# A change to a kernel

A Trainium2 kernel in raw Bass. Each change is traced through the code before it is run; then its result is given, and at the end why.

## The inputs

From the reference program:

~~~python
D_MODEL = 2048
BATCH = 1
SEQ = 256
DEPTH = 1
MEM_LEN = 256
HEAD_DIM = 64
A_WIDTH = 3 * D_MODEL // 8
A_HEADS = A_WIDTH // HEAD_DIM
A_PATTERNS = ((128, 1), (512, 4), (2048, 16))
B_WIDTH = D_MODEL // 4
B_HEADS = B_WIDTH // HEAD_DIM
BLOCK_Q = 128
C_HEADS = 4
C_VW = 3 * D_MODEL // 8
C_DV = C_VW // C_HEADS
C_DK = C_DV // 2
C_KW = C_HEADS * C_DK
C_GATE_RANK = 16
C_GATE_TAU = 16.0
C_CHUNK = 64
MIX_WIDTH = A_WIDTH + B_WIDTH + C_VW
PROJ_SPLITS = (A_WIDTH, A_WIDTH, A_WIDTH, B_WIDTH, B_WIDTH, B_WIDTH, B_HEADS, C_KW, C_KW, C_VW, C_VW, C_GATE_RANK)
PROJ_WIDTH = sum(PROJ_SPLITS)
CROSS_HEADS = 4
CROSS_DH = 128
CROSS_WIDTH = CROSS_HEADS * CROSS_DH
D_FF = ((8 * D_MODEL // 3 + 127) // 128) * 128
CONV_W = 3
REL_BUCKETS = 32
REL_MAX_DIST = 2048
EPS = 1e-6
NSA_HEADS = 8
NSA_KV_GROUPS = 2
NSA_HPG = NSA_HEADS // NSA_KV_GROUPS
NSA_HEAD_DIM = 128
NSA_WIDTH = NSA_HEADS * NSA_HEAD_DIM
NSA_KV_WIDTH = NSA_KV_GROUPS * NSA_HEAD_DIM
CMP_BLOCK = 32
def setup_inputs(seed=0):
    out = dict(first_inputs(seed))
    for name, value in second_inputs(seed + 1).items():
        if name != "x":
            out[name + "_2"] = value
    return out
def setup_inputs(seed=0):
    import zlib
    import numpy as np
    out = dict(_drawn_inputs(seed))
    spreads = {}
    factors = {'mem_norm': 6.445,
     'f_bias': 46.784,
     'c_gate_b': 3.023,
     'norm_cross': 8.0,
     'conv_b': 5.035,
     'ln1_w_2': 4.812,
     'cmp_pe_k_2': 116.183,
     'cmp_pe_v_2': 97.764,
     'gdn_norm_w_2': 22.223,
     'ln2_w_2': 13.176,
     'ln_f_w_2': 21.877,
     'norm_ffn': 3.702,
     'rel_table_2': 10.739,
     'cmp_w1_k_2': 2.686}
    for name, (base, spread) in spreads.items():
        noise = np.random.default_rng([zlib.crc32(name.encode()), seed]).standard_normal(out[name].shape)
        drawn = base * np.exp(spread * noise) if base else spread * noise
        out[name] = jnp.asarray(drawn.astype(out[name].dtype))
    for name, factor in factors.items():
        out[name] = (out[name] * factor).astype(out[name].dtype)
    return out
~~~

## The kernel

This version passes the check below. Parts that the changes do not touch are left out, as marked.

~~~python
import numpy as np
from contextlib import ExitStack
import concourse.bass as bass
from concourse import mybir
F32 = mybir.dt.float32
F32R = mybir.dt.float32r
ACT = mybir.ActivationFunctionType
ALU = mybir.AluOpType
AX = mybir.AxisListType
P = 128
S = 256
TT = S // P
D = 2048
KD = D // P
# ... lines 15 to 17 left out
CH = 512
# ... lines 19 to 21 left out
A_W, A_H, A_D = 768, 12, 64
B_W, B_H = 512, 8
# ... lines 24 to 31 left out
N_H, N_G, N_D = 8, 2, 128
N_CMP, CB, CSTR, CHID = 15, 32, 16, 256
G_H, G_D = 8, 128
FF2 = 8192
P2_KC, P2_VC, P2_Q, P2_KS, P2_KW, P2_VS, P2_VW = 0, 256, 512, 1536, 1792, 2048, 2304
P2_N = 2560
REL = 32
TOE = 384
# ... lines 40 to 44 left out
    four = [4] * 4
# ... lines 46 to 56 left out
def build(nc, t_in, out):
    ctx = ExitStack()
    with ctx:
        def sb(name, shape, dt=F32, c=ctx):
            return c.enter_context(nc.sbuf_tensor(name, shape, dt))
        def sem(name):
            return ctx.enter_context(nc.semaphore(name))
        pe_, act_, dve_ = nc.tensor, nc.scalar, nc.vector
# ... lines 65 to 71 left out
        ident = sb("ident", [P, P])
        tri = sb("tri", [P, TT, S])
        gains = sb("gains", [P, 6, KD])
# ... lines 75 to 78 left out
        wk = [ctx.enter_context(nc.psum_tensor(f"wk{i}", [P, 512], F32)) for i in range(6)]
# ... lines 80 to 82 left out
        toe2 = nc.dram_tensor("toe2_scratch", (P, N_H * TOE), F32, kind="Internal").ap()
# ... lines 84 to 88 left out
        evac = [sem("evac0"), sem("evac1")]
        at_end = {k: sem(f"{k}_stage") for k in ("pe", "act", "dve")}
        landed = {}
        stages = []
# ... lines 93 to 136 left out
            def load(self, e):
                def body(n, first):
                    for j in range(self.ipc):
                        i = self.b + n * self.ipc + j
                        if not (first and self.b + j < RAW):
                            e.wait_ge(lo_ready, (i - RAW + 1) * 2)
                        elif self.b == 0:
                            x_load(e, j)
                        e.dma_start(w_raw[:, (self.slot(n, j)) % RAW, 0:self.cols(j)],
                                    self.w[bass.ds(n * self.ipc + j, 1), :, 0:self.cols(j)].rearrange(
                                        "a p f -> p (a f)")).then_inc(raw_ready[self.slot(n, j) % RAW], 16)
                self.chunks(e, body)
# ... lines 149 to 262 left out
            def pe(self, e):
                def body(n, first):
                    for j in range(self.ipc):
                        self.pe_item(e, n, j, first)
                        if first and ("pe", j) in self.behind:
                            self.behind["pe", j](e)
                        if self.epi and j == 0 and not first:
                            self.epi.pe(e, n - 1)
                    if first and "pe" in self.after_first:
                        self.after_first["pe"](e)
                self.chunks(e, body)
                if self.epi and not self.epi_later:
                    self.epi.pe(e, self.n - 1)
# ... lines 276 to 285 left out
        def rows_to(dst, width=CH, f=ACT.Copy, norm=None):
            def ea(e, n):
                if norm:
                    e.wait_ge(scaled, norm.ready)
                act_.activation(dst[:, 0, bass.ds(n * width, width)], acc[0][:, 0:width], f,
                                scale=norm.inv(0) if norm else 1.0).then_inc(evac[0], 1)
            def ed(e, n, t):
                o = dst[:, t, bass.ds(n * width, width)]
                if norm:
                    dve_.tensor_scalar(o, acc[t][:, 0:width], norm.inv(t), None, ALU.mult).then_inc(evac[t], 1)
                else:
                    dve_.tensor_copy(o, acc[t][:, 0:width]).then_inc(evac[t], 1)
            return ea, ed
# ... lines 299 to 323 left out
        fenced = {k: sem(f"{k}_fence") for k in ("pe", "act", "dve")}
        fences = [0]
        class Together:
# ... lines 327 to 346 left out
            def pieces(self, k, e):
                walks = {}
                for q, i, p in self.order[k]:
                    w = self.work[i]
                    if p == 0:
                        for other in fenced:
                            if other != k and self.after.get(i):
                                e.wait_ge(fenced[other], max(self.through[other][d] for d in self.after[i]))
                        walks[i] = w.walk(k, e)
                    next(walks[i])
                    if p == w.parts - 1:
                        for _ in walks[i]:
                            pass
                        e.drain().then_inc(fenced[k], 1)
# ... lines 361 to 395 left out
        def to_lhs(src, n, hi, lo, kt0=0, gain=None):
# ... lines 397 to 399 left out
            def pe(e):
                for p in range(n // 2):
                    if p >= W:
                        e.wait_ge(turned_lo, base + p - W + 1)
                    for i in (2 * p, 2 * p + 1):
                        for t in range(TT):
                            c = (i % 2) * S + t * P
                            mm = pe_.matmul(wk[p % W][:, c:c + P], src(t, i), ident[:], start=True, stop=True,
                                            is_transpose=True)
                    mm.then_inc(turned, 1)
            def act(e):
                for p in range(n // 2):
# ... lines 412 to 416 left out
                    else:
                        for i in (2 * p, 2 * p + 1):
                            ins = act_.activation(hi[:, kt0 + i, :], b[:, (i % 2) * S:(i % 2 + 1) * S], ACT.Copy,
                                                  scale=gain[:, i:i + 1])
# ... lines 421 to 436 left out
        def turn(name, src, n, hi, lo, kt0=0):
            s = Steps(name, *to_lhs(src, n, hi, lo, kt0))
            s.unmet = True
            s.lhs_from = (turns[0] - n // 2, kt0)
            return s
# ... lines 442 to 448 stand in the diff
            B = len(banks)
            def pe(e):
# ... lines 451 to 458 stand in the diff
                                        start=True, stop=True, is_transpose=True)
                    mm.then_inc(tr_done, 1)
                    if i % per == per - 1 or i == len(pairs) - 1:
# ... lines 462 to 468 stand in the diff
                    act_.activation(dst, bank, ACT.Copy,
                                    scale=1.0 if scale is None else scale[i]).then_inc(tr_out, 1)
                    if i % per == per - 1 or i == len(pairs) - 1:
                        yield
            parts = -(-len(pairs) // per)
            if parts == 1:
                return (lambda e: list(pe(e))), (lambda e: list(act(e))), None, 1
            return pe, act, None, parts
# ... lines 477 to 500 left out
        class Along:
            def __init__(self, gemm, gain, junk, row=None, turns_=True, hi=h_hi, lo=h_lo, banks=(4, 5), block=None,
                         ready=None):
# ... lines 504 to 520 left out
            def out(self, e, c):
                for t in range(TT):
                    e.wait_ge(evac[t], self.gemm.c + c + 1)
# ... lines 524 to 543 left out
            def turn(self, e, c, pairs=None):
# ... lines 545 to 549 left out
                for p in pairs or (2 * c, 2 * c + 1):
                    if p >= B:
                        e.wait_ge(turned_lo, self.base + p - B + 1)
# ... lines 553 to 611 left out
        def norm_to_lhs(name, src, rows, hi, lo, gain, need=None):
# ... lines 613 to 616 left out
            def pe(e):
                if need:
                    need(e)
                tp(e)
# ... lines 621 to 635 left out
        s_max = sem("s_max")
# ... lines 637 to 656 left out
        def attention(name, units, L, PT, need=None, needs={}, pe_needs={}, v_need=None, scores_first=False):
# ... lines 658 to 805 left out
        def load(e, name, dst, src, after=None):
            if name not in landed:
                landed[name] = sem("in_" + name)
            if after is not None:
                for k in at_end:
                    e.wait_ge(at_end[k], after)
            e.dma_start(dst, src).then_inc(landed[name], 16)
        def got(e, name, loads=1):
            if name not in landed:
                landed[name] = sem("in_" + name)
            e.wait_ge(landed[name], 16 * loads)
        pool_steps = []
        def at(label):
            return [s.name for s in stages].index(label)
        def in_blocks(name, src, n, kt0, lhs_of, ready, each=1, banks=None):
# ... lines 821 to 825 left out
            def pe(e):
                for b in range(blocks):
                    ready(e, b)
                    for p in range(b * each, (b + 1) * each):
                        if p >= B:
                            e.wait_ge(turned_lo, base + p - B + 1)
                        for i in (2 * p, 2 * p + 1):
                            for t in range(TT):
                                c = (i % 2) * S + t * P
                                mm = pe_.matmul(banks[p % B][:, c:c + P], src(t, i), ident[:], start=True, stop=True,
                                                is_transpose=True)
                        mm.then_inc(turned, 1)
                    yield
                yield
# ... lines 840 to 928 left out
        def toe_pe(e):
            got(e, "toe_tables", 6)
            e.wait_ge(turned_lo, Mix.base + 4)
            for i in range(2):
                pe_.matmul(wk[2 + i][0:(A_H, N_H)[i], 0:TOE], trel[i], tw[i], start=True, stop=True).then_inc(toe_mm, 1)
        def toe_dve(e):
            got(e, "toe_tables", 6)
            for i in range(2):
                e.wait_ge(toe_mm, i + 1)
                dve_.tensor_tensor(tsum[i], wk[2 + i][0:(A_H, N_H)[i], 0:TOE], tadd[i], ALU.add).then_inc(toe_out, 1)
# ... lines 939 to 948 left out
            def f(e):
                got(e, f"x{c}")
                for p in (2 * c, 2 * c + 1):
                    if p >= len(wk):
                        e.wait_ge(turned_lo, Mix.base + p - len(wk) + 1)
                    for i in (2 * p, 2 * p + 1):
                        for t in range(TT):
                            o = (i % 2) * S + t * P
                            mm = pe_.matmul(wk[p % len(wk)][:, o:o + P], x[:, t, i * P:(i + 1) * P], ident[:],
                                            start=True, stop=True, is_transpose=True)
                    mm.then_inc(turned, 1)
            return f
        def mix_hi(c):
            def f(e):
                for p in (2 * c, 2 * c + 1):
                    e.wait_ge(turned, Mix.base + p + 1)
                    for i in (2 * p, 2 * p + 1):
                        ins = act_.activation(h_hi[:, i, :], wk[p % len(wk)][:, (i % 2) * S:(i % 2 + 1) * S], ACT.Copy,
                                              scale=gains[:, 0, i:i + 1])
                    ins.then_inc(turned_hi, 1)
            return f
        def mix_lo(c):
            def f(e):
                for p in (2 * c, 2 * c + 1):
                    e.wait_ge(turned_hi, Mix.base + p + 1)
                    for i in (2 * p, 2 * p + 1):
                        ins = dve_.scalar_tensor_tensor(
                            out=h_lo[:, i, :], in0=wk[p % len(wk)][:, (i % 2) * S:(i % 2 + 1) * S],
                            scalar=gains[:, 0, i:i + 1], in1=h_hi[:, i, :].bitcast(F32), op0=ALU.mult,
                            op1=ALU.subtract)
# ... lines 979 to 996 stand in the diff
        stages.append(Steps("start", start_pe, start_act, start_dve))
        stages[-1].unmet = True
        mix = Mix
        lhs = (h_hi, h_lo)
# ... lines 1001 to 1027 left out
        def chunk_out(e, g, n):
            for t in range(TT):
                e.wait_ge(evac[t], g.c + n + 1)
# ... lines 1031 to 1084 left out
        def small1_act(e):
# ... lines 1086 to 1093 left out
            e.wait_ge(scaled, mix.norm.ready)
# ... lines 1095 to 1141 left out
        def toeplitz(e, name, dst, table, heads, at_stage, some=None):
            if name not in landed:
                landed[name] = sem("in_" + name)
            for k in at_stage:
                e.wait_ge(*at_stage[k])
            for h in some or range(heads):
                for c0, w, off in ((0, P, 255), (P, S, 127)):
                    src = bass.AP(tensor=table.tensor, offset=h * TOE + off, ap=[[heads * TOE - 1, P], [1, w]])
                    e.dma_start(dst(h)[:, c0:c0 + w], src).then_inc(landed[name], 16)
# ... lines 1151 to 1399 left out
        wout_ac.lhs_wait = {0: lambda e: e.wait_ge(turned_lo, turn_oc.lhs_from[0] + 3),
                            1: lambda e: e.wait_ge(o_lo, att.lows + 10), 2: lambda e: e.wait_ge(o_lo, att.lows + A_H)}
        wout_b = Gemm("wout_b", (ob1_hi, ob1_lo), 0, None, b_ed)
        wout_b.lhs_wait = {0: lambda e: e.wait_ge(o_lo, att.lows + A_H + B_H)}
# ... lines 1404 to 1456 left out
        co.lhs_wait = {0: lambda e: e.wait_ge(o_lo, att_x.lows + X_H)}
# ... lines 1458 to 1460 left out
            def pe(e):
                for c, part in jobs:
                    if part == 0:
                        a.turn(e, c)
                    yield
# ... lines 1466 to 1485 left out
        works = [toe, mix_rest, small1, turn_c, gla, turn_oc, turn_a, turn_b, att, mem_steps,
                 along_steps(cross, [(c, part) for q, c, part in cross_jobs]), turn_xk, turn_xq, att_x,
                 along_steps(ffn, [(c, part) for q, c, part in ffn_jobs])]
# ... lines 1489 to 1540 left out
        class Hidden:
# ... lines 1542 to 1546 left out
            def pe(self, e, n):
                i = self.base + n
                for t in range(TT):
                    e.wait_ge(evac[t], self.chunk0 + n + 1)
# ... lines 1551 to 1564 left out
            def act(self, e, n, part):
                i, k = self.base + n, self.tiles
                if self.kind == "conv":
# ... lines 1568 to 1574 left out
                    else:
                        e.wait_ge(ep_conv, i + 1)
                        act_.activation(cv[:, 0:k, :], cv[:, 0:k, :], ACT.Silu).then_inc(ep_silu, 1)
# ... lines 1578 to 1614 left out
        def up(name, kind, kt0, ct0, tiles, f, width=CH, norm=None, first=False):
# ... lines 1616 to 1644 left out
        down_b = down("down_b", hidden, 2)
        up_t.hand_epilogue_to(down_b)
        ar.close()
        ar2 = ExitStack()
        oa_hi = sb("oa_hi", [P, 8, S], F32R, ar2)
        oa_lo = sb("oa_lo", [P, 8, S], F32R, ar2)
        sm = sb("sm", [P, 368], F32, ar2)
# ... lines 1652 to 1660 stand in the diff
        pt2 = lp2[:, 2 * TOE:].rearrange("p (a b) -> p a b", a=2)
        tt2f = tt2[:].rearrange("p a b -> p (a b)")
        final = Along(down_b, gains[:, 4, :], sq[:].rearrange("p a b -> p (a b)"), row_nf)
        ln1 = final
# ... lines 1665 to 1671 left out
        win2 = Gemm("win2", lhs, 0, *rows_to(p2, norm=ln1.norm))
        win2.lhs_from = final.lhs_from
# ... lines 1674 to 1679 left out
            def pe(e):
                for q, c, part in jobs:
                    if part == 1:
                        final.turn(e, c)
                    yield
# ... lines 1685 to 1706 left out
        def rescale_dve(e):
# ... lines 1708 to 1817 left out
            dve_.tensor_tensor(kdec_s, gend, grow, ALU.subtract).then_inc(s2_cp, 1)
            yield
# ... lines 1820 to 1833 stand in the diff
        w2c = p2[:, 0, 4 * TOE:2048].rearrange("p (k a c) -> p k a c", k=2, a=2)
        hc = p2[0:30, 1, 4 * TOE:2048].rearrange("p (k c) -> p k c", k=2)
        h_t = misc[:, 304:424].rearrange("p (k a c) -> p k a c", k=2, a=2)
# ... lines 1837 to 1846 stand in the diff
        f_sum, f_hi_s = sem("flat_sum"), sem("flat_hi")
        def flat_dve(e):
            got(e, "small2", 4)
# ... lines 1850 to 1871 left out
        def flat_act(e):
# ... lines 1873 to 1877 left out
            act_.activation(flat_hi[:, 2 * FW:2048], lp2[:, 1100:1100 + 2048 - 2 * FW], ACT.Copy)
# ... lines 1879 to 1896 stand in the diff
                    e.sem_inc(evac[0], 1)
                else:
# ... lines 1899 to 1915 stand in the diff
            e.wait_ge(c_act, 1)
# ... lines 1917 to 1934 stand in the diff
        def z_act(e, n):
            e.wait_ge(x_out, 16)
            z_ea(e, n)
# ... lines 1938 to 1951 stand in the diff
            v = (P2_VS, P2_VW)[i - 1] + g * P
            return Unit(q, tt2[:, (12, 14)[i - 1] + g, :], lambda kt: p2[:, kt, v:v + P], CAUSAL, N_D ** -0.5,
                        bias2(h), **kw)
        def bias2_there(e):
            e.wait_ge(landed["bias2"], 16 * 2 * N_H)
            seen = (P - CB) // CSTR + 1
            for k in range(TT):
                b = bias_c[:, k * 120:(k + 1) * 120].rearrange("p (h n) -> p h n", h=4)
                full = p2[:, k, 0:4 * TOE].rearrange("p (h c) -> p h c", h=4)
                dve_.tensor_copy(b[:, :, 0:seen], full[:, :, CB - 1:P:CSTR])
# ... lines 1962 to 2022 stand in the diff
                            ins.then_inc(v_done, 1)
                    if d < 3:
# ... lines 2025 to 2033 stand in the diff
            return a[:, t, c0:c0 + n * P].rearrange("p (h c) -> p h c", c=P)
        def per_head(v, n):
# ... lines 2036 to 2051 stand in the diff
            for t in range(TT):
                dve_.tensor_scalar(rtn[:, t * 16:t * 16 + 8], rtn[:, t * 16:t * 16 + 8], G_D ** -0.5, None, ALU.mult)
            e.drain()
# ... lines 2055 to 2069 stand in the diff
            be = sm[:, 320:336]
            dve_.tensor_tensor(be, beta, expg, ALU.mult)
            e.drain()
            for t in range(TT):
                dve_.tensor_tensor(heads_of(pg, t, 0, 8), heads_of(pg, t, 1024, 8),
                                   per_head(be[:, t * 8:t * 8 + 8], 8), ALU.mult)
# ... lines 2076 to 2082 stand in the diff
        def rates_pe(e):
            got(e, "lmask2")
# ... lines 2085 to 2091 stand in the diff
            "m_copied", "t", "t_copied", "scores_done")]
        def w4(i):
# ... lines 2094 to 2096 left out
        at_f = tg[:, 20:24, :].rearrange("p a b -> p (a b)")
# ... lines 2098 to 2103 left out
        def delta(b):
            hs = range(4 * b, 4 * b + 4)
            z4, z2, zl, zm = 4 * b, 2 * b, 2 * NL * b, 2 * (NL - 1) * b - 2
            def pe(e):
                for t in range(TT):
                    for o in range(2):
                        for j, h in enumerate(hs):
                            one = ident[0:8, h:h + 1].to_broadcast([8, P])
                            gc, gn = gtt[:, 0, t * P:(t + 1) * P], gtt[:, 1, t * P:(t + 1) * P]
# ... lines 2113 to 2131 left out
                for t in range(TT):
                    e.wait_ge(d_l, z2 + t + 1)
                    for j in range(4):
                        mm = pe_.matmul(bank4[2 * t][:, j, :], LT[t][:, j, :], ident[:], start=True, stop=True,
                                        is_transpose=True)
# ... lines 2137 to 2173 left out
            def dve(e):
# ... lines 2175 to 2197 left out
                for t in range(TT):
# ... lines 2199 to 2202 left out
                    dve_.tensor_tensor(TR[t], bc(ident[:], 4), TR[t], ALU.subtract).then_inc(d_Tc, 1)
# ... lines 2204 to 2218 left out
        def state(b):
# ... lines 2220 to 2252 left out
            def act(e):
# ... lines 2254 to 2264 left out
                act_.activation(heads_of(pg, 1, 2048 + 512 * b, 4), bank4[0], ACT.Copy).then_inc(y_o, 1)
                yield
            def dve(e):
# ... lines 2268 to 2273 left out
                for j, h in hs:
                    o = pg[:, 1, 2048 + h * P:2048 + (h + 1) * P]
                    dve_.scalar_tensor_tensor(out=o, in0=bank4[5][:, j, :], scalar=expg[:, 8 + h:9 + h], in1=o,
# ... lines 2277 to 2284 stand in the diff
                e.wait_ge(gates_out[n % 2], 16 * (n // 2))
            act_.activation(x[:, t, 1024 + (n % 2) * CH:1024 + (n % 2 + 1) * CH], acc[t][:],
# ... lines 2287 to 2293 stand in the diff
                    e.wait_ge(evac[t], merge.c + n + 1)
                e.dma_start(gate_dram[:, :, n * CH:(n + 1) * CH],
# ... lines 2296 to 2301 stand in the diff
        after_gdn = len(stages)
        def gates_back(e):
            for k in at_end:
                e.wait_ge(at_end[k], after_gdn)
            for n in range(merge.n):
# ... lines 2307 to 2312 left out
        def gnorm_act(e):
            for t in range(TT):
                act_.activation(pg[:, t, 1024:2048], pg[:, t, 2048:3072], ACT.Square).then_inc(o_sq, 1)
            yield
            e.wait_ge(o_rt, 1)
            act_.activation(sso, sso, ACT.Sqrt, scale=1.0 / G_D, bias=eps_c[:]).then_inc(o_rt, 1)
            yield
# ... lines 2320 to 2326 stand in the diff
            yield
            for t in range(TT):
                e.wait_ge(o_sq, t + 1)
                ins = dve_.tensor_reduce(sso[:, t * 8:(t + 1) * 8], heads_of(pg, t, 1024, 8), AX.X, ALU.add)
# ... lines 2331 to 2344 left out
        def pa_ed(e, n, t):
# ... lines 2346 to 2348 left out
            dve_.tensor_tensor(g, acc[t][:], g, ALU.mult).then_inc(evac[t], 1)
        def pb_ed(e, n, t):
# ... lines 2351 to 2353 left out
            dve_.tensor_tensor(g, acc[t][:], g, ALU.mult).then_inc(evac[t], 1)
# ... lines 2355 to 2367 left out
        def merged_to(e, k):
            if k == 8:
                e.wait_ge(item_done, pb.b + pb.n * pb.ipc)
# ... lines 2371 to 2375 left out
        def ln2_jobs():
            w0 = pa.n * pa.ipc + pb.n * pb.ipc
            jobs = sorted((w0 + wo.ipc * (c + 1) + part, part, c) for c in range(ln2.blocks) for part in range(2))
            jobs = jobs[:-2]
            def pe(e):
                for q, part, c in jobs:
                    if part == 0:
                        ln2.turn(e, c)
                    yield
# ... lines 2385 to 2394 left out
        along, along_slots = ln2_jobs()
# ... lines 2396 to 2400 left out
        def x_back(e):
            e.wait_ge(fenced["dve"], together.through["dve"][0])
# ... lines 2403 to 2414 left out
        pool_steps.append(lambda e: load(e, "norm_out", row_out[:], t_in["ln_f"].to_broadcast([P, D]),
                                         after=before_f2 + 1))
# ... lines 2417 to 2423 left out
        last = Along(down2, None, sq[:].rearrange("p a b -> p (a b)"), row_out, turns_=False)
# ... lines 2425 to 2441 left out
        def end_act(e):
            last.squares(e, last.blocks - 1)
            e.wait_ge(a_summed, last.sums + 1)
            act_.activation(st[:, 98:100], st[:, 96:98], ACT.Sqrt, scale=1.0 / D, bias=eps_c[:]).then_inc(squared, TT)
            e.wait_ge(scaled, last.first.ready)
            act_.activation(x[:, 1, 0:LEFT], x[:, 1, 0:LEFT], ACT.Copy, scale=last.first.inv(1)).then_inc(y_done[0], 1)
        def end_dve(e):
            e.wait_ge(a_squares, last.gained + last.blocks)
            last.summed(e, 80, 96).then_inc(a_summed, 1)
            e.wait_ge(squared, last.first.base + TT)
# ... lines 2452 to 2455 left out
            dve_.tensor_scalar(x[:, 0, 0:LEFT], x[:, 0, 0:LEFT], last.first.inv(0), None, ALU.mult).then_inc(y_done[0], 1)
            for t in range(TT):
                dve_.scalar_tensor_tensor(out=x[:, t, LEFT:D], in0=x[:, t, LEFT:D], scalar=last.first.inv(t),
                                          in1=row_out[:, LEFT:D], op0=ALU.mult, op1=ALU.mult).then_inc(y_done[1], 1)
        stages.append(Steps("norm_out", None, end_act, end_dve))
        arf.close()
        out_done = sem("out_done")
# ... lines 2463 to 2470 stand in the diff
            e.dma_start(out[:, :, 0:LEFT], x[:, :, 0:LEFT]).then_inc(out_done, 16)
            e.wait_ge(y_done[1], TT)
# ... lines 2473 to 2572 left out
    q, kc, vc, ks, vs, kw, vw, ng, qkv, z, ga, gb = o[:12]
# ... lines 2574 to 2604 left out
    t_in = {k: nc.dram_tensor("in_" + k, v.shape, F32, kind="ExternalInput").ap() for k, v in arrays.items()}
# ... lines 2606 to 2609 left out
~~~

## The check

Each version is built for the chip and then run in the instruction-level simulator with its race detector on. The run must end, and the outputs must be finite and agree with the reference within bounds. A version can fail by a data race, a semaphore race, a deadlock, NaN or inf, wrong values, a read of memory that it has not written, or a refusal by the build. The simulator fills memory that was never written with NaN and refuses most reads of bytes that still belong to an earlier tile.

## Change 1, to the kernel above

~~~diff
--- before.py
+++ after.py
@@ -442,7 +442,7 @@
         tr_done = sem("tr_done")
         tr_out = sem("tr_out")
         tr_groups = [0]
-        def to_tiles(pairs, scale=None, banks=None, per=4, ready=None):
+        def to_tiles(pairs, scale=None, banks=None, per=4, ready=None, paired=False):
             base = tr_groups[0]
             tr_groups[0] += len(pairs)
             banks = banks or (wk[0], wk[1], wk[2], wk[3])
@@ -451,8 +451,10 @@
                 for i, (src, dst) in enumerate(pairs):
                     if ready and i % per == 0:
                         ready(e, i // per)
-                    if i >= B:
+                    if i >= B and not paired:
                         e.wait_ge(tr_out, base + i - B + 1)
+                    if i >= B and paired and i % 2 == 0:
+                        e.wait_ge(tr_out, base + i - B + 2)
                     for t in range(TT):
                         a = src(t)
                         mm = pe_.matmul(banks[i % B][0:a.shape[1], t * P:(t + 1) * P], a, ident[:],
@@ -462,7 +464,7 @@
                         yield
             def act(e):
                 for i, (src, dst) in enumerate(pairs):
-                    e.wait_ge(tr_done, base + i + 1)
+                    e.wait_ge(tr_done, base + (i | 1 if paired else i) + 1)
                     bank = banks[i % B][0:dst.shape[0], 0:S]
                     if len(dst.shape) == 3:
                         bank = bank.rearrange("p (t c) -> p t c", t=TT)
@@ -979,18 +981,18 @@
                     ins.then_inc(turned_lo, 1)
             return f
         def start_pe(e):
-            got(e, "ident")
+            got(e, "constants", 2)
             mix_turn(0)(e)
             mix_turn(1)(e)
         def start_dve(e):
             dve_.memset(ones[:], 1.0)
             dve_.memset(eps_c[:], EPS)
-            got(e, "gains")
+            got(e, "constants", 2)
             for c in range(2):
                 mix_lo(c)(e)
                 Gemm.every[0].make_lo(e, 0, c)
         def start_act(e):
-            got(e, "gains")
+            got(e, "constants", 2)
             for c in range(2):
                 mix_hi(c)(e)
                 Gemm.every[0].make_hi(e, 0, c)
@@ -1652,9 +1654,12 @@
         gtt = sb("gtt", [8, 2, S], F32, ar2)
         arg = ExitStack()
         pg = sb("pg", [P, TT, 3072], F32, arg)
+        argc = ExitStack()
+        cw2 = sb("cw2", [P, 24, 4], F32, argc)
+        cmt = sb("cmt", [P, 2, P], F32, argc)
         arn = ExitStack()
+        tt2 = sb("tt2", [P, 16, S], F32, arn)
         p2 = sb("p2", [P, TT, P2_N], F32, arn)
-        tt2 = sb("tt2", [P, 16, S], F32, arn)
         lp2 = sb("lp2", [P, 4 * TOE], F32, arn)
         misc = sb("misc", [P, 1024], F32, arn)
         l2 = lp2[:, 0:2 * TOE].rearrange("p (a b) -> p a b", a=2)
@@ -1820,14 +1825,9 @@
         small2 = Steps("small2", small2_pe, small2_act, small2_dve, 1 + QUARTERS)
         small2b = Steps("small2b", small2b_pe, small2b_act, small2b_dve, 5)
         def turn2(name, chunk, first, tiles):
-            pe, act, dve, parts = to_tiles([
-                ((lambda t, c=first + i * P: p2[:, t, c:c + P]), tt2[:, tile, :]) for i, tile in enumerate(tiles)])
-            def pe_after(e):
-                for t in range(TT):
-                    e.wait_ge(evac[t], win2.c + chunk + 1)
-                return pe(e)
-            return Steps(name, pe_after, act, dve, parts)
-        after_turn2 = len(stages) + 1
+            return Steps(name, *to_tiles([
+                ((lambda t, c=first + i * P: p2[:, t, c:c + P]), tt2[:, tile, :]) for i, tile in enumerate(tiles)],
+                ready=lambda e, part: chunk_out(e, win2, chunk + part)))
         def bias2(h):
             return p2[:, h // 4, (h % 4) * TOE:(h % 4 + 1) * TOE]
         pe_t = misc[:, 240:304].rearrange("p (k r) -> p k r", k=2)
@@ -1837,10 +1837,11 @@
         kc_t = misc[:, 424:454]
         vc_r = misc[0:N_CMP, 512:768].rearrange("p (g c) -> p g c", g=2)
         def nsa_pool(e):
-            load(e, "w2c", w2c, t_in["w2c"], after=after_turn2)
-            toeplitz(e, "bias2", bias2, toe2, N_H, {k: (at_end[k], after_turn2) for k in at_end})
+            turned_k = {k: (fenced[k], second.through[k][W_TK]) for k in fenced}
+            toeplitz(e, "bias2", bias2, toe2, N_H, turned_k)
+            load(e, "w2c", w2c, t_in["w2c"])
+        pool_steps.append(nsa_pool)
         pool_steps.append(spill_x)
-        pool_steps.append(nsa_pool)
         flat_hi = oa_hi[:].rearrange("p a b -> p (a b)")
         flat_lo = oa_lo[:].rearrange("p a b -> p (a b)")
         FW = 960
@@ -1879,18 +1880,15 @@
             yield
         z_rows = x[:, :, 0:1024]
         along, along_slots = along_final()
-        w0 = down_b.n * down_b.ipc
-        stages.append(Together("down_b+win2", [down_b, win2], [
+        small2_works = [
             along, small2, turn2("turn_kv_c", 0, P2_KC, range(8, 12)), Steps("flat", None, flat_act, flat_dve, 2),
-            small2b, turn2("turn_q", 2, P2_Q, range(0, 8)), turn2("turn_k", 3, P2_KS, range(12, 16)),
-            Steps("rescale", None, None, rescale_dve, 2)],
-            [along_slots, [w0 + 4, w0 + 5, w0 + 5, w0 + 6, w0 + 6], [w0 + 5], [w0 + 7, w0 + 8],
-             [w0 + 7, w0 + 8, w0 + 9, w0 + 10, w0 + 11], [w0 + 13, w0 + 14], [w0 + 17], [w0 + 18, w0 + 19]],
-            {1: [0], 2: [0], 3: [1, 2], 4: [1], 5: [2, 3], 6: [5], 7: [0]}))
+            small2b, turn2("turn_q", 1, P2_Q, range(0, 8)), turn2("turn_k", 3, P2_KS, range(12, 16)),
+            Steps("rescale", None, None, rescale_dve, 2)]
         class Compress(Gemm):
             def tile(self, a, kt, t):
                 c = self.kt0 + kt * 30
                 return a[:, c:c + P]
+        cmp = []
         for k, name in enumerate(("cmp_k", "cmp_v")):
             def ed(e, n, t, k=k):
                 if t == 0:
@@ -1899,17 +1897,20 @@
                     dve_.tensor_copy(hc[:, k, :], acc[1][0:30, 0:CHID]).then_inc(evac[1], 1)
             g = Compress(name, (flat_hi, flat_lo), k * FW, None, ed)
             g.tiles = range(1, 2)
-            stages.append(g)
-        c_act, c_tr, c_ht, c_mm = [sem(n) for n in ("cmp_gelu", "cmp_turned", "cmp_hidden", "cmp_out")]
+            cmp.append(g)
+        c_act, c_tr, c_ht, c_mm, c_done = [sem(n) for n in (
+            "cmp_gelu", "cmp_turned", "cmp_hidden", "cmp_out", "cmp_copied")]
         def cmp_act(e):
+            e.wait_ge(evac[1], cmp[1].c + 1)
             act_.activation(hc, hc, ACT.Gelu_apprx_tanh).then_inc(c_act, 1)
             yield
             e.wait_ge(c_tr, 1)
-            act_.activation(h_t.rearrange("p k a c -> p (k a c)"), wk[0][:, 0:120], ACT.Copy).then_inc(c_ht, 1)
+            act_.activation(h_t.rearrange("p k a c -> p (k a c)"), wk[5][:, 0:120], ACT.Copy).then_inc(c_ht, 1)
             yield
             e.wait_ge(c_mm, 1)
-            act_.activation(kc_t, wk[1][:, 0:30], ACT.Copy)
-            act_.activation(vc_r, wk[2][0:N_CMP, 0:256].rearrange("p (g c) -> p g c", g=2), ACT.Copy)
+            act_.activation(kc_t, wk[5][:, 128:158], ACT.Copy)
+            act_.activation(vc_r, wk[5][0:N_CMP, 256:512].rearrange("p (g c) -> p g c", g=2),
+                            ACT.Copy).then_inc(c_done, 1)
             yield
         def cmp_pe(e):
             yield
@@ -1917,18 +1918,18 @@
             for k in range(2):
                 for a in range(2):
                     c = (2 * k + a) * 30
-                    mm = pe_.matmul(wk[0][:, c:c + 30], hc[:, k, a * P:(a + 1) * P], ident[0:30, 0:30],
+                    mm = pe_.matmul(wk[5][:, c:c + 30], hc[:, k, a * P:(a + 1) * P], ident[0:30, 0:30],
                                     start=True, stop=True, is_transpose=True)
             mm.then_inc(c_tr, 1)
             yield
             e.wait_ge(c_ht, 1)
             got(e, "w2c")
             for a in range(2):
-                pe_.matmul(wk[1][:, 0:30], w2c[:, 0, a, :], h_t[:, 0, a, :], start=a == 0, stop=a == 1)
+                pe_.matmul(wk[5][:, 128:158], w2c[:, 0, a, :], h_t[:, 0, a, :], start=a == 0, stop=a == 1)
             for g in range(2):
                 for a in range(2):
-                    mm = pe_.matmul(wk[2][0:N_CMP, g * P:(g + 1) * P], h_t[:, 1, a, g * N_CMP:(g + 1) * N_CMP],
-                                    w2c[:, 1, a, :], start=a == 0, stop=a == 1)
+                    mm = pe_.matmul(wk[5][0:N_CMP, S + g * P:S + (g + 1) * P],
+                                    h_t[:, 1, a, g * N_CMP:(g + 1) * N_CMP], w2c[:, 1, a, :], start=a == 0, stop=a == 1)
             mm.then_inc(c_mm, 1)
             yield
         z_ea, z_ed = rows_to(z_rows, norm=ln1.norm)
@@ -1938,14 +1939,14 @@
         def z_dve(e, n, t):
             e.wait_ge(x_out, 16)
             z_ed(e, n, t)
-        stages.append(Together("z+compress", [Gemm("z", lhs, 0, z_act, z_dve)],
-                               [Steps("compress", cmp_pe, cmp_act, None, 3)], [0, 2, 4]))
+        z = Gemm("z", lhs, 0, z_act, z_dve)
+        compress = Steps("compress", cmp_pe, cmp_act, None, 3)
         def branch(h, i):
             g = h // 4
             q = tt2[:, h, :]
             def gate(qt):
                 return gate3[:, qt * 24 + h * 3 + i:qt * 24 + h * 3 + i + 1]
-            kw = dict(gate=gate, first=i == 0, last=i == 2, hi=oa_hi[:, h, :], lo=oa_lo[:, h, :])
+            kw = dict(gate=gate, first=i == 1, last=i == 0, hi=oa_hi[:, h, :], lo=oa_lo[:, h, :])
             if i == 0:
                 return Unit(q, kc_t[:, g * N_CMP:(g + 1) * N_CMP], lambda kt: vc_r[:, g, :], [(0, [0]), (1, [0])],
                             N_D ** -0.5, bias_c[:, h * 30:(h + 1) * 30], kw=N_CMP, **kw)
@@ -1962,61 +1963,65 @@
                 dve_.memset(b[:, :, seen:N_CMP], NEG)
                 dve_.tensor_copy(b[:, :, N_CMP:2 * N_CMP], full[:, :, P + CB - 1:TOE:CSTR])
             e.drain()
-        nsa = attention("attention_nsa", [branch(h, i) for h in range(N_H) for i in range(3)], l2, pt2, bias2_there)
-        last_item = 6 * 4 - 1
-        beside = [min(i, last_item) for i in range(nsa.parts)]
-        stages.append(Together("nsa+win2g", [Gemm("win2g", lhs, 0, *rows_to(pg, norm=ln1.norm))], [nsa],
-                               [(beside, [min(q + 1, last_item) for q in beside])]))
+        nsa = attention("attention_nsa", [branch(h, i) for h in range(N_H) for i in (1, 2, 0)], l2, pt2, bias2_there,
+                        pe_needs={2: lambda e: e.wait_ge(c_done, 1)}, v_need=lambda e: chunk_out(e, win2, 4))
+        win2g = Gemm("win2g", lhs, 0, *rows_to(pg, norm=ln1.norm))
         arn.close()
         argt = ExitStack()
         tg = sb("tg", [P, 24, S], F32, argt)
         wg = sb("wg", [P, 11, 512], F32, argt)
-        cw2 = sb("cw2", [P, 24, 4], F32, argt)
-        cmt = sb("cmt", [P, 2, P], F32, argt)
         wgf = wg[:].rearrange("p a b -> p (a b)")
         lmask2 = tg[:, 16:20, :].rearrange("p a b -> p (a b)").rearrange("p (l i) -> p l i", l=8)
-        before_conv = len(stages) - 1
         def conv_pool(e):
-            load(e, "cw2", cw2[:], t_in["conv2"], after=before_conv)
-            load(e, "cmt", cmt[:], t_in["cmt"])
-            load(e, "gn", gn_bc, t_in["gdn_norm"].to_broadcast([P, P]))
+            load(e, "conv2", cw2[:], t_in["conv2"])
+            load(e, "conv2", cmt[:], t_in["cmt"])
+            load(e, "conv2", gn_bc, t_in["gdn_norm"].to_broadcast([P, P]))
         pool_steps.append(conv_pool)
         gn_bc = tri[:, 1, 0:P]
-        v_tr, v_first, v_done = sem("qkv_turned"), sem("conv_first"), sem("conv_all")
+        v_tr, v_first, v_done, v_silu = sem("qkv_turned"), sem("conv_first"), sem("conv_all"), sem("conv_silu")
+        conv_banks = (wk[5], wk[0], wk[1])
+        CONV = 12
+        def conv_bank(i):
+            return conv_banks[(i // 2) % 3][:, (i % 2) * S:(i % 2 + 1) * S]
         def conv_pe(e):
-            for i in range(24):
-                if i >= 4:
-                    e.wait_ge(v_done, i - 3)
-                for t in range(TT):
-                    mm = pe_.matmul(wk[i % 4][:, t * P:(t + 1) * P], pg[:, t, i * P:(i + 1) * P], ident[:],
-                                    start=True, stop=True, is_transpose=True)
+            for p in range(CONV):
+                if p % 2 == 0:
+                    chunk_out(e, win2g, p // 2)
+                if p == 1:
+                    e.wait_ge(s_max, nsa.ub + 3 * N_H)
+                if p >= 3:
+                    e.wait_ge(v_done, 2 * p - 4)
+                for i in (2 * p, 2 * p + 1):
+                    for t in range(TT):
+                        mm = pe_.matmul(conv_bank(i)[:, t * P:(t + 1) * P], pg[:, t, i * P:(i + 1) * P], ident[:],
+                                        start=True, stop=True, is_transpose=True)
                 mm.then_inc(v_tr, 1)
-                if i % 2:
-                    yield
+                yield
             yield
         def conv_act(e):
-            got(e, "cw2")
-            for i in range(26):
-                if i < 24:
-                    e.wait_ge(v_tr, i + 1)
-                    act_.activation(tg[:, i, :], wk[i % 4][:, 0:S], ACT.Copy, scale=cw2[:, i, 3:4]).then_inc(v_first, 1)
-                if i % 6 == 1 and i > 6:
-                    k = i // 6 - 1
-                    e.wait_ge(v_done, 6 * k + 6)
-                    act_.activation(tg[:, 6 * k:6 * k + 6, :], tg[:, 6 * k:6 * k + 6, :], ACT.Silu)
-                if i == 25:
+            got(e, "conv2", 3)
+            for p in range(CONV + 1):
+                for i in (2 * p, 2 * p + 1):
+                    if p < CONV:
+                        e.wait_ge(v_tr, p + 1)
+                        act_.activation(tg[:, i, :], conv_bank(i), ACT.Copy, scale=cw2[:, i, 3:4]).then_inc(v_first, 1)
+                if p >= 2 and p % 2 == 0:
+                    e.wait_ge(v_done, 2 * p)
+                    four = tg[:, 2 * p - 4:2 * p, :]
+                    act_.activation(four, four, ACT.Silu).then_inc(v_silu, 1)
+                if p == CONV:
+                    chunk_out(e, z, 1)
                     act_.activation(z_rows, z_rows, ACT.Silu)
-                if i % 2:
-                    yield
+                yield
         def conv_dve(e):
-            got(e, "cw2")
+            got(e, "conv2", 3)
             for i in range(0, 24, 2):
                 for k in range(2):
                     e.wait_ge(v_first, i + k + 1)
                 for d in range(1, 4):
                     for k in range(2):
                         a = tg[:, i + k, d:S]
-                        ins = dve_.scalar_tensor_tensor(out=a, in0=wk[(i + k) % 4][:, 0:S - d],
+                        ins = dve_.scalar_tensor_tensor(out=a, in0=conv_bank(i + k)[:, 0:S - d],
                                                         scalar=cw2[:, i + k, 3 - d:4 - d], in1=a, op0=ALU.mult,
                                                         op1=ALU.add)
                         if d == 3:
@@ -2025,9 +2030,13 @@
                         e.drain()
                 yield
             yield
-        gdn = [Steps("conv2", conv_pe, conv_act, conv_dve, 13)]
-        gdn.append(Steps("rows2", *to_tiles([
-            ((lambda t, i=i: tg[:, i, t * P:(t + 1) * P]), pg[:, :, i * P:(i + 1) * P]) for i in range(24)])))
+        def bank_halves(*banks):
+            return [b[:, c:c + S] for b in banks for c in (0, S)]
+        conv2 = Steps("conv2", conv_pe, conv_act, conv_dve, CONV + 1)
+        rows2_base = tr_groups[0]
+        rows2 = Steps("rows2", *to_tiles([
+            ((lambda t, i=i: tg[:, i, t * P:(t + 1) * P]), pg[:, :, i * P:(i + 1) * P]) for i in range(24)],
+            banks=bank_halves(wk[2], wk[3], wk[4]), paired=True, ready=lambda e, part: e.wait_ge(v_silu, part + 1)))
         n_sq, n_rt, n_qk = sem("qk_squared"), sem("qk_root"), sem("qk_unit")
         ssn, rtn = sm[:, 256:288], sm[:, 288:320]
         def heads_of(a, t, c0, n):
@@ -2036,16 +2045,23 @@
             return v.unsqueeze(2).to_broadcast([P, n, P])
         def unit_act(e):
             for t in range(TT):
+                if t == 0:
+                    e.drain()
                 act_.activation(wgf[:, t * 2048:(t + 1) * 2048], pg[:, t, 0:2048], ACT.Square).then_inc(n_sq, 1)
+                yield
             e.wait_ge(n_rt, 1)
             act_.activation(ssn, ssn, ACT.Sqrt, bias=eps_c[:]).then_inc(n_rt, 1)
+            yield
+            yield
         def unit_dve(e):
             for t in range(TT):
                 e.wait_ge(n_sq, t + 1)
                 ins = dve_.tensor_reduce(ssn[:, t * 16:(t + 1) * 16],
                                          wgf[:, t * 2048:(t + 1) * 2048].rearrange("p (h c) -> p h c", c=P), AX.X,
                                          ALU.add)
-            ins.then_inc(n_rt, 1)
+                if t:
+                    ins.then_inc(n_rt, 1)
+                yield
             e.wait_ge(n_rt, 2)
             dve_.reciprocal(rtn, ssn)
             e.drain()
@@ -2055,15 +2071,20 @@
             for t in range(TT):
                 a = heads_of(pg, t, 0, 16)
                 dve_.tensor_tensor(a, a, per_head(rtn[:, t * 16:(t + 1) * 16], 16), ALU.mult)
+                yield
+        unit2 = Steps("unit2", None, unit_act, unit_dve, 4)
+        def value_dve(e):
+            e.wait_ge(tr_out, rows2_base + 24)
+            for t in range(TT):
                 b = heads_of(pg, t, 2048, 8)
                 dve_.tensor_tensor(b, b, per_head(beta[:, t * 8:t * 8 + 8], 8), ALU.mult)
-        gdn.append(Steps("unit2", None, unit_act, unit_dve))
-        after_conv = {k: fences[0] + 2 for k in fenced}
-        gdn.append(Steps("turn_qk", *to_tiles([
-            ((lambda t, i=i: pg[:, t, i * P:(i + 1) * P]), tg[:, i, :]) for i in range(16)])))
+        value2 = Steps("value2", None, None, value_dve)
+        turn_qk = Steps("turn_qk", *to_tiles([
+            ((lambda t, i=i: pg[:, t, i * P:(i + 1) * P]), tg[:, i, :]) for i in range(16)],
+            banks=bank_halves(wk[4], wk[5], wk[0], wk[1]), paired=True))
         def lmask_pool(e):
-            for k, n in after_conv.items():
-                e.wait_ge(fenced[k], n)
+            for k in fenced:
+                e.wait_ge(fenced[k], second.through[k][W_ROWS])
             load(e, "lmask2", lmask2, t_in["lmask"])
         pool_steps.append(lmask_pool)
         def rates_dve(e):
@@ -2076,7 +2097,6 @@
             e.drain()
             k0 = heads_of(pg, 0, 1024, 8)
             dve_.tensor_tensor(k0, k0, per_head(kdec_s[:, 0:8], 8), ALU.mult)
-            got(e, "cmt")
             e.wait_ge(pairs_turned, 1)
             dve_.tensor_copy(pair_rows, wk[4][:, 0:P])
             e.drain()
@@ -2085,7 +2105,7 @@
             pe_.matmul(wk[4][:, 0:P], lmask2[:, 0, :], ident[:], start=True, stop=True,
                        is_transpose=True).then_inc(pairs_turned, 1)
         pairs_turned, pair_rows = sem("pair_mask_turned"), lmask2[:, 7, :]
-        gdn.append(Steps("rates", rates_pe, None, rates_dve))
+        rates = Steps("rates", rates_pe, None, rates_dve)
         NL = 7
         d_e, d_m, d_x, d_l, d_lt, d_ltc, d_qk, d_c, d_M, d_Mc, d_T, d_Tc, d_at = [sem("delta_" + n) for n in (
             "exponents", "masked", "decays", "gram_scaled", "l_turned", "l_copied", "scores", "level", "m",
@@ -2277,8 +2297,7 @@
                                               op0=ALU.mult, op1=ALU.add)
                 yield
             return Steps(f"state{b}", pe, act, dve, 4)
-        for b in range(2):
-            gdn += [delta(b), state(b)]
+        delta0, state0, delta1, state1 = [f(b) for b in range(2) for f in (delta, state)]
         gates_out = [sem("gates_out0"), sem("gates_out1")]
         def gate_ea(e, n, t):
             if n >= 2 and t == 0:
@@ -2287,7 +2306,34 @@
                             ACT.Sigmoid, scale=ln1.norm.inv(t)).then_inc(evac[t], 1)
         merge = Gemm("merge", lhs, 0, gate_ea, None)
         merge.both_act = True
-        stages.append(Together("gdn+merge", [merge], gdn))
+        I_2, I_G = down_b.n * down_b.ipc, down_b.n * down_b.ipc + 36
+        works = small2_works + [compress, nsa, conv2, rows2, unit2, value2, turn_qk, rates, delta0, state0, delta1,
+                                state1]
+        (W_FINAL, W_S2, W_TKV, W_FLAT, W_S2B, W_TQ, W_TK, W_SCALE, W_CMP, W_NSA, W_CONV, W_ROWS, W_UNIT, W_VAL, W_TQK,
+         W_RATES, W_D0, W_ST0, W_D1, W_ST1) = range(len(works))
+        def from_(first, *offsets):
+            return [first + o for o in offsets]
+        def delta_slots(first, later):
+            levels = [first + 2 + i // 2 for i in range(2, 2 * NL)]
+            return ([first - later] + [first + 1, first + 2] + levels, [first, first + 1, first + 2] + levels)
+        n0 = I_2 + 29
+        second = Together("second_block", [down_b, win2] + cmp + [z, win2g, merge], works, [
+            along_slots, from_(I_2, 4, 5, 5, 6, 6), ([I_2 + 5], [I_2 + 6]), from_(I_2, 7, 8),
+            (from_(I_2, 7, 8, 9, 11, 12), from_(I_2, 7, 8, 9, 10, 12)), (from_(I_2, 10, 13), from_(I_2, 11, 14)),
+            ([I_2 + 17], [I_2 + 18]), from_(I_2, 18, 19), (from_(I_2, 29, 29, 30), from_(I_2, 29, 30, 31)),
+            (list(range(n0, n0 + 28)), list(range(n0 + 1, n0 + 29))),
+            (from_(I_G, 17, 18, 19, 20, 21, 22, 22, 23, 23, 24, 24, 25, 26),
+             from_(I_G, 18, 19, 20, 21, 22, 23, 23, 24, 24, 25, 25, 26, 27)),
+            (from_(I_G, 21, 23, 24, 25, 26, 28), from_(I_G, 22, 24, 25, 26, 27, 29)),
+            from_(I_G, 27, 28, 29, 30), [I_G + 30],
+            (from_(I_G, 31, 31, 32, 32), from_(I_G, 32, 32, 33, 33)), [I_G + 33],
+            delta_slots(I_G + 34, 1), from_(I_G, 43, 43, 44, 44), delta_slots(I_G + 45, 0),
+            from_(I_G, 54, 54, 55, 55)],
+            {W_S2: [W_FINAL], W_TKV: [W_FINAL], W_FLAT: [W_S2, W_TKV], W_S2B: [W_S2], W_TQ: [W_TKV], W_TK: [W_TQ],
+             W_SCALE: [W_FINAL], W_NSA: [W_TK, W_S2B], W_TQK: [W_UNIT, W_CONV], W_RATES: [W_TQK, W_VAL],
+             W_D0: [W_TQK, W_VAL], W_ST0: [W_D0], W_D1: [W_ST0], W_ST1: [W_D1]})
+        cmp[0].lhs_wait = {0: lambda e: [e.wait_ge(fenced[k], second.through[k][W_FLAT]) for k in ("act", "dve")]}
+        stages.append(second)
         def gates_pool(e):
             for n in range(merge.n):
                 for t in range(TT):
@@ -2296,6 +2342,7 @@
                             x[:, :, 1024 + (n % 2) * CH:1024 + (n % 2 + 1) * CH]).then_inc(gates_out[n % 2], 16)
         pool_steps.append(gates_pool)
         argt.close()
+        argc.close()
         ob_hi = sb("ob_hi", [P, 8, S], F32R, arg)
         ob_lo = sb("ob_lo", [P, 8, S], F32R, arg)
         gm = sb("gm", [P, TT, 2 * D], F32, arg)
@@ -2320,7 +2367,6 @@
             yield
             yield
         def gnorm_dve(e):
-            got(e, "gn")
             for t in range(TT):
                 z = heads_of(z_rows, t, 0, 8)
                 dve_.tensor_tensor(z, z, bc(gn_bc, 8), ALU.mult)
@@ -2463,8 +2509,8 @@
         block = ctx.enter_context(nc.Block())
         @block.sync
         def _(e):
-            load(e, "ident", ident[:], t_in["ident"])
-            load(e, "gains", gains[:], t_in["gains"])
+            load(e, "constants", ident[:], t_in["ident"])
+            load(e, "constants", gains[:], t_in["gains"])
             for g in Gemm.every:
                 g.load(e)
             e.wait_ge(y_done[0], TT)
~~~

### Trace

1. Hunks, in diff order.
   - `to_tiles` gains `paired`: `tr_out` waits in twos, `tr_done` waits on `i | 1`.
   - Start steps: `ident` and `gains` share the semaphore `constants`.
   - Allocation: `cw2` and `cmt` move to `argc` after `pg`; `tt2` now precedes `p2`.
   - `turn2`: a per-part `ready` calls `chunk_out`; `turn_q` starts at chunk 1.
   - `nsa_pool`: waits `fenced` through W_TK, loads `bias2` then `w2c`, and goes before `spill_x`.
   - compress: everything in `wk[5]`, new semaphore `c_done`, and a wait on `evac[1]`.
   - nsa: branch order 1, 2, 0; new `pe_needs` and `v_need`.
   - conv2: pairs in `wk[5]`, `wk[0]`, `wk[1]`; new `v_silu`; loads counted on `conv2`.
   - rows2 and turn_qk: bank halves. `unit2` is split and `value2` is new.
   - Five stages become one `Together`, with slots and a dependency map. `cmp[0]` gets `lhs_wait`. The waits on `cmt` and `gn` go, and the sync loads are renamed.

2. `constants`: two loads of +16 in flight share a semaphore. Each reader waits `got(e, "constants", 2)`, that is 32, the full sum, which only both completions can give. The early-fill hazard that the Trainium skill's DMA page describes needs an intermediate threshold, and there is none. `conv2` is the same: three loads, 48 waited by ACT and DVE. The later DVE reads of `cmt` and `gn_bc` follow `conv_dve`'s wait for all three.

3. `paired` with B=6 (rows2). At i=6 PE waits `base + 6 - 6 + 2`, so tiles 0 and 1, both halves of `wk[2]`, are evacuated. At i=7 there is no wait and it is the same bank. At i=22 it waits base+18, so tiles 16 and 17 are out. ACT at i=0 waits `(0|1)+1` = 2, so PE has finished both halves before ACT reads the bank. No PE write meets an ACT read in one bank. Parts hold four tiles, so a pair never straddles a yield. B=8 in turn_qk: i=8 waits base+2, which is right. A bank half is 256 columns and `t*P:(t+1)*P` stays inside.

4. Addresses. From the arn start: `tt2` 0..16384, `p2` 16384..36864, `lp2` to 43008, `misc` to 47104. `tg` covers 0..24576 and `wg` 24576..47104. The old `cw2` and `cmt` sat at 47104..48512; they now sit below arn at 1408 bytes, so the peak is unchanged. `tg` tile i is exactly `tt2` tile i for i<16; tiles 16..23 are `p2[:, 0, 0:2048]`.

5. conv2 overlaps nsa in time. Can `act_.activation(tg[:, i, :], ...)` overwrite a query or key still being read? n0 = I_2+29 and I_G = I_2+36, so conv PE part 0, at I_G+17, is n0+24. nsa index 9 sorts before conv index 10. nsa has 28 PE slots for 24 units; `attention` is left out, so the part that issues unit 23's scores is not printed. If it is part 23 or 24, the scores precede conv's transposes on PE, and matmuls complete in program order. The `v_tr` wait then orders ACT after them. The wait at p=1, `s_max >= nsa.ub + 3 * N_H` (24 units), agrees with all scores having been issued by then.

6. The V operands of branches 1 and 2 are at `p2` columns 2048 and up. For row 0 that is byte 24576 on, in `wg` and outside `tg`. `wg` is first written by `unit_act` at I_G+27; the last nsa slot elsewhere is I_G+21. ACT has by then waited `v_done` 24, from DVE conv parts up to slot 26, and `v_tr` 12 from PE. The l2, pt2, misc and bias reads are behind it.

7. rows2 PE begins at I_G+21 in `wk[2]`, and nothing in the map makes it follow nsa. `v_silu` 1 comes from ACT p=2, slot 20, before the last nsa part on ACT and DVE at slot 21. Is `wk[2]` or `wk[3]` still being read there? nsa's bank use is left out. Conv takes `wk[5]` at once and `wk[0]`, `wk[1]` after `s_max`, so transposes and output presumably lie in 2, 3 and 4. A copy of transposed probabilities must precede the PE value matmul that consumes it, which precedes rows2 on PE. `wk[4]` is first used at i=4, part 1, behind `v_silu` 2, from ACT p=4 at slot 22 after `v_done` 8 (DVE slot 21, where nsa goes first). That covers slot 21. The printed lines show no conflict.

8. conv counts. p=3 reuses `wk[5]` and waits `v_done` 2; p=11 waits 18, tiles 16 and 17 of pair 8. `v_tr` counts pairs and ACT waits p+1. DVE waits `v_first` for both tiles before reading their shared bank. `v_silu` reaches 6 at p=12, ACT slot 27; rows2 part 5 is at PE slot 28. win2g chunk 5 covers items 20..23 and p=10 is at slot 24. No cycle appears.

9. compress. cmp_v's result gates ACT through `evac[1] >= cmp[1].c + 1`; cmp_k's copy is earlier on DVE. `wk[5]` columns 0:120, 128:158 and 256:512 hold successive groups. Each finishes before the next `start`, so clearing the bank's bits loses no open sum. PE writes 128:158 only after `c_ht`, so the ACT read is over. `c_done` gates unit 2 on PE (I_2+31), and ACT's part is also at I_2+31 with compress ordered first. conv's later use of `wk[5]` follows that wait.

10. `evac[0]` is incremented by DVE in cmp (`e.sem_inc(evac[0], 1)`) and by ACT in win2 and z, now without a stage boundary. Could DVE's count stand in for ACT's win2 chunk 4? The Gemm's DVE wait is left out. If it waits for the finished cmp chunk, that chunk needs weight parts made by ACT after its win2 evacuation, which orders the two. z's ACT increments need DVE's later low parts. This stays an uncertainty, with no printed line against it.

11. Pool. `bias2` overwrites `p2` columns 0:1536 and `w2c` 1536:2048 after turn_k (chunk 3, columns 1536..2048) is fenced. turn_q uses chunks 1 and 2, columns 512..1536, matching `chunk + part`. `gn_bc` overwrites `tri[:, 1, 0:P]` behind the same fences; the old version loaded it during nsa, because `before_conv` is the count of stages before nsa. `spill_x` is now behind W_TK at slot 18, and z's first evacuation, after item 31, needs `x_out`. Its own waits are left out.

12. Late dependencies. delta0 follows TQK and VAL but not RATES. On PE the index order puts rates first, and on DVE the slot order does. PE's first delta part writes exponents from `gtt`, which rates does not write in the printed lines. `rates_dve` reads `wk[4]` after `pairs_turned`; whether delta touches `wk[4]` that early is left out. lmask waits for the rows2 fences before overwriting tiles 16..19. value2 waits `tr_out` rows2_base+24. unit2's yields are 4 on each engine. merge ends at I_G+55, equal to state1's last slot.

13. Weighing. No printed line yields a certain fault. The possible ones are a race in rows2 or delta0 banks and a count race on `evac[0]`, and each rests on unseen lines. The riskiest new access is conv's ACT write of `tg` over `tt2` beside nsa; the `v_tr` wait, behind PE program order, closes it if the scores are issued by part 24. The forecast is a pass, with a data race as the main alternative.

Verdict before the run: it passes the check (chance of passing: 68 in 100).

### Result

The version passed the check. It also gave the right result on a Trainium2 chip.

## Why change 1 passed

A near version failed with a data race:

~~~text
PsumBankConflict: PSUM bank conflict (core 0): Activation READ(wk5) and the earlier PE WRITE(wk5) both use PSUM bank 7, partitions 0-31, and nothing orders them: the earlier instruction is PE instruction #7435 and engine Activation is only synchronized with PE instructions through #7433.
Prior Instruction I-8003 :  PE Matmult out=[dt.float32@wk5_set+384:[[512, 128], [1, 128]]] in=[dt.float32@ident_set:[[128, 128], [1, 128]], dt.float32@pg_set+3200:[[6144, 128], [1, 128]]] start_tensor_calc=True stop_tensor_calc=True is_transpose=True tile_size=(128, 128) tile_position=(0, 0)  update:S[qkv_turned]++1
[cut]
~~~

From that version to this one:

~~~diff
--- before.py
+++ after.py
@@ -443,5 +443,5 @@
         tr_out = sem("tr_out")
         tr_groups = [0]
-        def to_tiles(pairs, scale=None, banks=None, per=4, ready=None):
+        def to_tiles(pairs, scale=None, banks=None, per=4, ready=None, paired=False):
             base = tr_groups[0]
             tr_groups[0] += len(pairs)
@@ -452,6 +452,8 @@
                     if ready and i % per == 0:
                         ready(e, i // per)
-                    if i >= B:
+                    if i >= B and not paired:
                         e.wait_ge(tr_out, base + i - B + 1)
+                    if i >= B and paired and i % 2 == 0:
+                        e.wait_ge(tr_out, base + i - B + 2)
                     for t in range(TT):
                         a = src(t)
@@ -463,5 +465,5 @@
             def act(e):
                 for i, (src, dst) in enumerate(pairs):
-                    e.wait_ge(tr_done, base + i + 1)
+                    e.wait_ge(tr_done, base + (i | 1 if paired else i) + 1)
                     bank = banks[i % B][0:dst.shape[0], 0:S]
                     if len(dst.shape) == 3:
@@ -1994,5 +1996,5 @@
                         mm = pe_.matmul(conv_bank(i)[:, t * P:(t + 1) * P], pg[:, t, i * P:(i + 1) * P], ident[:],
                                         start=True, stop=True, is_transpose=True)
-                    mm.then_inc(v_tr, 1)
+                mm.then_inc(v_tr, 1)
                 yield
             yield
@@ -2002,5 +2004,5 @@
                 for i in (2 * p, 2 * p + 1):
                     if p < CONV:
-                        e.wait_ge(v_tr, i + 1)
+                        e.wait_ge(v_tr, p + 1)
                         act_.activation(tg[:, i, :], conv_bank(i), ACT.Copy, scale=cw2[:, i, 3:4]).then_inc(v_first, 1)
                 if p >= 2 and p % 2 == 0:
@@ -2035,5 +2037,5 @@
         rows2 = Steps("rows2", *to_tiles([
             ((lambda t, i=i: tg[:, i, t * P:(t + 1) * P]), pg[:, :, i * P:(i + 1) * P]) for i in range(24)],
-            banks=bank_halves(wk[2], wk[3], wk[4]), ready=lambda e, part: e.wait_ge(v_silu, part + 1)))
+            banks=bank_halves(wk[2], wk[3], wk[4]), paired=True, ready=lambda e, part: e.wait_ge(v_silu, part + 1)))
         n_sq, n_rt, n_qk = sem("qk_squared"), sem("qk_root"), sem("qk_unit")
         ssn, rtn = sm[:, 256:288], sm[:, 288:320]
@@ -2080,5 +2082,5 @@
         turn_qk = Steps("turn_qk", *to_tiles([
             ((lambda t, i=i: pg[:, t, i * P:(i + 1) * P]), tg[:, i, :]) for i in range(16)],
-            banks=bank_halves(wk[4], wk[5], wk[0], wk[1])))
+            banks=bank_halves(wk[4], wk[5], wk[0], wk[1]), paired=True))
         def lmask_pool(e):
             for k in fenced:
~~~

The riskiest place is the new sharing of one PSUM bank by two transposed tiles. `conv_bank(i)` gives tiles 2p and 2p+1 the two halves of one bank, and `bank_halves` does the same for rows2 and turn_qk. PE fills the second half while ACT could already be reading the first. Here `mm.then_inc(v_tr, 1)` stands after both tiles and ACT waits `e.wait_ge(v_tr, p + 1)`, so ACT reads only once PE has left the bank. In the other direction `e.wait_ge(v_done, 2 * p - 4)` covers both tiles of the bank's last user. In `to_tiles`, `paired` does both: `(i | 1 if paired else i) + 1` on `tr_done` and `base + i - B + 2` on `tr_out`.

The near version incremented `v_tr` per tile and ACT waited `i + 1`. Its message shows this: the PE write at `wk5_set+384` from `pg_set+3200` is tile 1, t=1, in the second half (384 = 256 + 128; 3200 = 3072 + 128). ACT was synchronized only through #7433, while the write is #7435. The ACT read is likely tile 0 in the first half; the message does not print its range. The rule, no two engines in one bank and quadrant unordered, comes from the message and from the Trainium skill's PSUM page, which says to guard by bank and not by address.

The trace in hindsight. The forecast was right. Step 3 decided it for `to_tiles`: at i=0 ACT waits for 2, at i=6 PE waits base+2, at i=22 base+18. Step 8 gives the conv2 counts: pair counting in `v_tr`, and p=11 waiting 18. Step 1 miscounts: six stages become one `Together`, since the old loop appended `cmp_k` and `cmp_v` as two stages beside the four `Together` stages; nothing later rests on that count. Step 5 rested on the left-out body of `attention`, step 7 on its unseen bank use ("presumably"), step 10 on the unseen Gemm waits, step 11 on those of `spill_x`, step 12 on early delta banks. The pass settles for the simulator's race detector the doubts about rows2 in `wk[2]` and `wk[3]`, `evac[0]`, and delta0 beside rates. Step 13 ranked the `tg` write over `tt2` above the bank halves as the riskiest access; the near version failed at the bank halves.

To carry over. When a change puts two tiles in halves of one PSUM bank, and the second half is filled without waiting for the read of the first, check that the reader waits for the last write to the whole bank, and that the refill waits for the last read of both halves.
